# A change to a kernel

A Trainium2 kernel in raw Bass. Each change is traced through the code before it is run; then its result is given, and at the end why.

## The inputs

From the reference program:

~~~python
D_MODEL = 1024
BATCH = 1
SEQ = 512
DEPTH = 2
DA_HEADS = 8
DA_HEAD_DIM = 64
DA_WIDTH = DA_HEADS * 2 * DA_HEAD_DIM
SSD_WIDTH = D_MODEL
SSD_HEAD_DIM = 64
SSD_HEADS = SSD_WIDTH // SSD_HEAD_DIM
SSD_GROUPS = 2
SSD_STATE = 128
SSD_CONV = 4
SSD_CHUNK = 128
SSD_CONV_DIM = SSD_WIDTH + 2 * SSD_GROUPS * SSD_STATE
SW_HEADS = 16
SW_KV_HEADS = 2
SW_GQ = SW_HEADS // SW_KV_HEADS
SW_HEAD_DIM = 64
SW_WIDTH = SW_HEADS * SW_HEAD_DIM
SW_KV_WIDTH = SW_KV_HEADS * SW_HEAD_DIM
WINDOW = 128
Q_BLOCK = 128
EPS = 1e-5
N_EVEN = (DEPTH + 1) // 2
N_ODD = DEPTH // 2
EVEN_IN = 4 * DA_WIDTH + SSD_WIDTH + SSD_CONV_DIM + SSD_HEADS
EVEN_SPLITS = [DA_WIDTH, 2 * DA_WIDTH, 3 * DA_WIDTH, 4 * DA_WIDTH,
               4 * DA_WIDTH + SSD_WIDTH, 4 * DA_WIDTH + SSD_WIDTH + SSD_CONV_DIM]
ODD_IN = 2 * SW_WIDTH + 2 * SW_KV_WIDTH
ODD_SPLITS = [SW_WIDTH, SW_WIDTH + SW_KV_WIDTH, SW_WIDTH + 2 * SW_KV_WIDTH]
DEPTH_2 = 1
HEAD_DIM = 64
SB_HEADS = 4
DSA_HEADS = 4
NSA_HEADS = 4
def setup_inputs(seed=0):
    out = dict(first_inputs(seed))
    for name, value in second_inputs(seed + 1).items():
        if name != "x":
            out[name + "_2"] = value
    return out
def setup_inputs(seed=0):
    import zlib
    import numpy as np
    out = dict(_drawn_inputs(seed))
    spreads = {}
    factors = {'conv_b_a': 2.788,
     'ssd_norm_a': 3.955,
     'lambda_q1_a': 8.0,
     'lambda_k1_a': 8.0,
     'lambda_k2_a': 2.8,
     'subln_a': 6.812,
     'norm_c': 7.126,
     'b_in_c': 4.336,
     'cmp_pos_k_2': 8.0,
     'cmp_pos_v_2': 3.475,
     'norm_mem_q_2': 8.0,
     'norm_mem_kv_2': 6.816,
     'sinks_c': 4.913,
     'norm_ffn_2': 8.0}
    for name, (base, spread) in spreads.items():
        noise = np.random.default_rng([zlib.crc32(name.encode()), seed]).standard_normal(out[name].shape)
        drawn = base * np.exp(spread * noise) if base else spread * noise
        out[name] = __import__('jax').numpy.asarray(drawn.astype(out[name].dtype))
    for name, factor in factors.items():
        out[name] = (out[name] * factor).astype(out[name].dtype)
    return out
~~~

## The kernel

This version passes the check below. Parts that the changes do not touch are left out, as marked.

~~~python
import math
from contextlib import ExitStack
import concourse.bass as bass
import numpy as np
from concourse import mybir
F32 = mybir.dt.float32
F32R = mybir.dt.float32r
ALU = mybir.AluOpType
ACT = mybir.ActivationFunctionType
AXX = mybir.AxisListType.X
P = 128
D = 1024
S = 512
NT = S // P
KD = D // P
# ... lines 16 to 23 left out
NFF = FF // P
N_CMP = 31
EPS_A = 1e-5
EPS_B = 1e-6
# ... lines 28 to 48 left out
for _n, _w in [("dt_bias", 16), ("a_log", 16), ("d_skip", 16), ("sinks", 16), ("lq1", 64), ("lk1", 64),
               ("lq2", 64), ("lk2", 64)]:
    ROWS[_n] = (_at, _w)
# ... lines 52 to 58 stand in the diff
for _n, _c in STAGES:
    START[_n] = _at
    _at += _c
N_UNITS = _at
def build(nc, w_dram, x_dram, mem_dram, const_dram, cols_dram, rows_dram, big_dram, out_dram):
    ctx = ExitStack()
    with ctx:
# ... lines 66 to 69 left out
        def at(name, shape, dtype, place):
            return nc.alloc_sbuf_tensor_at(name, shape, dtype, offset=base + 4 * place)
# ... lines 72 to 78 left out
        LINE = 512
# ... lines 80 to 82 left out
        H_PLACE, HL_PLACE = take(KD * S, LINE), take(KD * S, LINE)
        h_hi = at("h_hi", [P, KD, S], F32R, H_PLACE)
        h_lo = at("h_lo", [P, KD, S], F32R, HL_PLACE)
        ARENA = take(26624, LINE)
# ... lines 87 to 89 left out
        scr = sb("scr", [P, 4096], LINE)
# ... lines 91 to 96 left out
        ps = ctx.enter_context(nc.psum_tensor("ps", [P, 8, 512], F32))
# ... lines 98 to 111 left out
        def col(name, i=0, n=1):
            a = COLS[name][0] + i
            return cols[:, a:a + n]
# ... lines 115 to 117 left out
        def part(a, shape):
# ... lines 119 to 125 left out
        ident = const("ident")
        ss = small[:, 0:64]
        ms = small[:, 64:128]
        rs = small[:, 128:192]
        neg_half = small[:, 192:256]
# ... lines 131 to 136 left out
        weights_used = lasting_sem("weights_used")
# ... lines 138 to 148 left out
        last_read = {}
        def cut_high(act, u):
            act.wait_ge(raw_loaded[u % RAW], 16 * (u // RAW + 1))
            if u in last_read:
                act.wait_ge(*last_read[u])
            elif u - CUT >= first_unit[0]:
                act.wait_ge(weights_used, u - CUT + 1)
            act.activation(cut_hi[:, u % CUT, :], raw[:, u % RAW, :], ACT.Copy).then_inc(hi_ready, 1)
# ... lines 157 to 160 left out
        def unit(pe, u):
            pe.wait_ge(lo_ready, u + 1)
            return cut_hi[:, u % CUT, :], cut_lo[:, u % CUT, :]
        def product(pe, out, left, right, start, stop):
            a = pe.matmul(out, left[0], right[0], start=start, stop=False)
            pe.matmul(out, left[0], right[1], start=False, stop=False)
            return a, pe.matmul(out, left[1], right[0], start=False, stop=stop)
# ... lines 168 to 205 left out
        class Part:
            cuts = 0
# ... lines 208 to 211 left out
            def pe(self, pe):
                pass
            def act(self, act):
                pass
            def dve(self, dve):
                pass
            def pool(self, pool):
                pass
# ... lines 220 to 231 left out
            def act(self, act):
                act.dma_start(consts[:, 0:P], const_dram[:, 0:P]).then_inc(const_loaded, 16)
                act.dma_start(cols[:, :], cols_dram).then_inc(small_loaded, 16)
                act.dma_start(rows[:, :], rows_dram.partition_broadcast(P)).then_inc(small_loaded, 16)
            def pe(self, pe):
                pe.wait_ge(const_loaded, 16)
            def dve(self, dve):
                dve.memset(neg_half, -0.5).then_inc(setup_chain, 1)
            def pool(self, pool):
                pool.wait_ge(setup_chain, 1)
        class Lambda(Part):
            def act(self, act):
                act.wait_ge(lam_dots, 2)
                act.activation(small[:, 334:336], small[:, 332:334], ACT.Exp).then_inc(lam_exps, 1)
                act.activation(small[:, 336:352], row("a_log"), ACT.Exp).then_inc(lam_exps, 1)
                act.wait_ge(tables_loaded, 16)
# ... lines 248 to 264 left out
            def pe(self, pe):
                pe.wait_ge(tables_loaded, 16)
        class Norm(Part):
# ... lines 268 to 276 left out
            def act(self, act):
                for t in range(self.nt):
                    if self.ready:
                        act.wait_ge(*self.ready(t))
                    act.activation(self.xs[:, t, :], self.src[:, t, :], ACT.Square, scale=D ** -0.5,
                                   accum_out=ss[:, t:t + 1])\
# ... lines 283 to 289 left out
                for k in range(KD):
                    act.wait_ge(self.turned, k + 1)
                    act.activation(h_hi[:, k, 0:self.n_tok], ps[:, k, 0:self.n_tok], ACT.Copy,
                                   scale=col(self.gain, k)).then_inc(self.out_hi, 1)
            def add_eps(self, dve, t):
                dve.wait_ge(self.squared, t + 1)
                dve.tensor_scalar(ms[:, t:t + 1], ss[:, t:t + 1], self.eps, None, ALU.add).then_inc(self.mean, 1)
            def scale(self, dve, t):
                dve.wait_ge(self.rooted, t + 1)
                dve.tensor_scalar(self.xs[:, t, :], self.src[:, t, :], rs[:, t:t + 1], None, ALU.mult)\
                   .then_inc(self.scaled, 1)
# ... lines 301 to 305 left out
            def dve(self, dve):
# ... lines 307 to 318 left out
                for k in range(KD):
                    dve.wait_ge(self.out_hi, k + 1)
                    dve.scalar_tensor_tensor(h_lo[:, k, 0:self.n_tok], ps[:, k, 0:self.n_tok], col(self.gain, k),
                                             h_hi[:, k, 0:self.n_tok].bitcast(F32), ALU.mult, ALU.subtract)\
                       .then_inc(self.out_lo, 1)
            def pool(self, pool):
                for t in range(self.nt):
                    pool.wait_ge(self.mean, t + 1)
                    pool.tensor_tensor(rs[:, t:t + 1], ms[:, t:t + 1], neg_half[:, 0:1], ALU.pow)\
                        .then_inc(self.rooted, 1)
            def pe(self, pe):
                if self.after:
                    pe.wait_ge(*self.after.banks_read())
                for t in range(self.nt):
                    pe.wait_ge(self.scaled, t + 1)
                    for k in range(KD):
                        last = pe.transpose(ps[:, k, t * P:(t + 1) * P], self.xs[:, t, k * P:(k + 1) * P], ident)
                        if t == self.nt - 1:
                            last.then_inc(self.turned, 1)
        class Projection(Part):
            def __init__(self, tag, stage, jobs, outs, nt=NT, banks=(0, 1, 2, 3, 4, 5, 6, 7), norm=None, low="dve", beside=None):
                self.done, self.out_act, self.out_dve = sem(tag + "_done"), sem(tag + "_out_act"), sem(tag + "_out_dve")
                self.u0, self.jobs, self.outs, self.nt, self.banks = START[stage], jobs, outs, nt, banks
                self.n = self.cuts = dict(STAGES)[stage]
                self.pe_turns, self.span = KD * len(jobs), None
                self.starts = []
                for j, job in enumerate(jobs):
# ... lines 346 to 352 stand in the diff
                    for _ in range(1 if job[0] == "F" else nt):
                        self.widths.append(nt * P if job[0] == "F" else job[1])
                        self.last_unit.append(u - 1)
                assert u == self.n and len(self.widths) == len(outs), (tag, u, self.n)
            def bank(self, i, n):
                return ps[:, self.banks[i % len(self.banks)], 0:n]
            def all_read(self, pe):
                for who, done in (("act", self.out_act), ("dve", self.out_dve)):
                    n = sum(o[0] == who for o in self.outs)
                    if n:
                        pe.wait_ge(done, n)
            def emptied(self, pe, i):
                n_banks = len(self.banks)
                j = max((j for j in range(i) if self.banks[j % n_banks] == self.banks[i % n_banks]), default=-1)
                if j >= 0:
                    who = self.outs[j][0]
                    n = sum(o[0] == who for o in self.outs[:j + 1])
                    pe.wait_ge(self.out_act if who == "act" else self.out_dve, n)
            def pe(self, pe):
                u, i, n_tok = self.u0, 0, self.nt * P
                for job in self.jobs:
                    if job[0] == "F":
                        self.emptied(pe, i)
                        w = unit(pe, u)
                        for k in range(KD):
# ... lines 378 to 381 left out
                            if k == 0 and u:
                                a.then_inc(weights_used, 1)
                            if k < KD - 1:
                                yield
                        z.then_inc(self.done, 1)
# ... lines 387 to 393 left out
                    for k in range(KD):
                        if k % bk == 0:
                            w = unit(pe, u)
                        for t in range(self.nt):
                            a, z = product(pe, self.bank(i + t, n),
                                           (h_hi[:, k, t * P:(t + 1) * P], h_lo[:, k, t * P:(t + 1) * P]),
                                           [v[:, (k % bk) * n:(k % bk + 1) * n] for v in w], k == 0, k == KD - 1)
                            if k % bk == 0 and t == 0 and u:
                                a.then_inc(weights_used, 1)
                            if k == KD - 1:
                                z.then_inc(self.done, 1)
                        if k % bk == bk - 1:
                            u += 1
                        yield
# ... lines 408 to 414 stand in the diff
                            continue
                        act.wait_ge(self.done, i + 1)
                        bank = self.bank(i, self.widths[i])
                        if what == "copy":
                            act.activation(dst, bank, ACT.Copy, scale=arg).then_inc(self.out_act, 1)
                        elif what == "silu":
# ... lines 421 to 426 stand in the diff
            def dve(self, dve):
                for f in range(self.n + 1):
                    if self.low == "dve" and f < self.n:
                        cut_low(dve, self.u0 + f + 1)
                    for i, (who, what, dst, arg) in enumerate(self.outs):
                        if who != "dve" or self.last_unit[i] != f - 1:
                            continue
                        dve.wait_ge(self.done, i + 1)
# ... lines 435 to 454 left out
            def pool(self, pool):
                if self.low == "pool":
                    for f in range(1, self.n + 1):
                        cut_low(pool, self.u0 + f)
# ... lines 459 to 467 left out
            def act(self, act):
                for k in range(1, self.nk):
                    cut_high(act, self.u0 + k)
# ... lines 471 to 513 left out
            def pe(self, pe):
                for k in range(self.nk):
                    for t in range(NT):
                        last = pe.transpose(ps[:, k, t * P:(t + 1) * P], self.src(t, k), ident)
                    last.then_inc(self.turned, 1)
# ... lines 519 to 545 left out
            def pool(self, pool):
                for k in range(self.nk if self.gate else 0):
                    pool.wait_ge(self.out_hi, k + 1)
                    pool.tensor_tensor(self.dst(k)[1], self.gate(k), self.dst(k)[0].bitcast(F32),
                                       ALU.subtract).then_inc(self.out_lo, 1)
# ... lines 551 to 556 left out
            def pe(self, pe):
                if self.by_dve is None:
                    self.projection.all_read(pe)
                else:
                    pe.wait_ge(self.projection.out_dve, self.by_dve)
# ... lines 562 to 564 left out
            def pe(self, pe):
                pe.wait_ge(*self.attention.outputs)
        def attend(tag, units, maps=1, fill=None, squares=None, lead=None):
# ... lines 568 to 578 left out
            def pe_turns(step):
# ... lines 580 to 586 left out
            scored, maxed, expd, mixed, turned, pT_out, valued, out_done, dve_chain, esunk, squared = (
                sem(tag + "_" + m) for m in names)
# ... lines 589 to 599 left out
            NMAX, DEN, RDEN, ESINK, RATIO = 300, 308, 316, 324, 354
            class Attention(Part):
                cuts = fills
                squares_done = squared, n
                def pool(self, pool):
                    if lead:
                        lead.pool(pool, fill)
                    elif fill:
                        fill.pool(pool)
# ... lines 609 to 643 left out
                def act(self, act):
# ... lines 645 to 647 left out
                    for step in range(n + (LAG + 2 if squares else 2)):
                        for _ in range(turns(step)):
                            next(filler, None)
                        if step < n:
# ... lines 652 to 656 left out
                            for m in range(maps):
                                whole = u["mask"] is None
                                last = act.activation(prob(i, m), score(i, m) if whole else prob(i, m), ACT.Exp,
                                                      bias=stat(NMAX, i, m), scale=1.0 if whole else -1.0,
                                                      accum_out=stat(DEN, i, m))
# ... lines 662 to 741 left out
        def attend_pairs(tag, units, width, fill=None, lead=None, rest=None):
# ... lines 743 to 758 left out
                sem(tag + "_" + m) for m in names)
# ... lines 760 to 771 left out
            NMAX, DEN, RDEN, ESINK = 300, 308, 316, 324
# ... lines 773 to 775 left out
                def pool(self, pool):
                    if lead:
                        lead.pool(pool, fill)
                    elif fill:
                        fill.pool(pool)
# ... lines 781 to 938 left out
        for tok, what in ((v_tok, "copy"), (z_tok, "silu")):
# ... lines 940 to 953 left out
        units = []
# ... lines 955 to 991 left out
        gates = GateFill()
# ... lines 993 to 1003 left out
            def pe(self, pe):
                for t in range(NT):
                    last = pe.transpose(ps[:, 0, t * 16:(t + 1) * 16], dt_T[0:16, t * P:(t + 1) * P],
                                        ident[0:16, 0:16])
                last.then_inc(dt_turned, 1)
                gates.pe_turns(pe, 16)
# ... lines 1010 to 1020 left out
            def pool(self, pool):
                cut_low(pool, fill_g.u0 + 1)
# ... lines 1023 to 1140 left out
            def pool(self, pool):
                cut_low(pool, fill_g.u0 + 2)
                pool.wait_ge(*turn_out(6))
                pool.wait_ge(*turn_out(7))
                times_dt(pool, NT - 1, xdt_pool)
                cut_low(pool, fill_g.u0 + 3)
                root_heads(pool)
# ... lines 1148 to 1475 left out
        HALVES = (slice(0, 64), slice(64, 128))
# ... lines 1477 to 1515 left out
            def act(self, act):
                act.wait_ge(values_turned, 1)
                act.activation(v_tok, ps[:, 7, :].rearrange("p (t d) -> p t d", t=NT), ACT.Copy)
            def pe(self, pe):
                pe.wait_ge(norm_c.out_lo, 8)
                pe.wait_ge(in_c.out_dve, 2)
                for t in range(NT):
                    last = pe.transpose(ps[:, 7, t * P:(t + 1) * P], v_once[:, t * P:(t + 1) * P], ident)
                last.then_inc(values_turned, 1)
                pe.wait_ge(keys_c, 96)
# ... lines 1526 to 1528 left out
        units = []
# ... lines 1530 to 1543 left out
        fill_c.span = len(units) + 2
# ... lines 1545 to 1557 left out
            def act(self, act):
                for t in range(NT):
                    act.wait_ge(*self.before.ready(t))
                    act.activation(scr[:, t * D:(t + 1) * D], x[:, t, :], ACT.Square, scale=D ** -0.5,
                                   accum_out=ss[:, 32 + t:33 + t])\
                       .then_inc(self.squared, 1)
            def pool(self, pool):
                for t in range(NT):
                    pool.wait_ge(self.mean, t + 1)
                    pool.tensor_tensor(rs[:, 32 + t:33 + t], ms[:, 32 + t:33 + t], neg_half[:, 0:1], ALU.pow)\
                        .then_inc(self.rooted, 1)
            def scale(self, dve, t):
                dve.wait_ge(self.rooted, t + 1)
                dve.scalar_tensor_tensor(x[:, t, :], x[:, t, :], rs[:, 32 + t:33 + t], big_row[:, :],
                                         ALU.mult, ALU.mult).then_inc(self.scaled, 1)
            def add_eps(self, dve, t):
                dve.wait_ge(self.squared, t + 1)
                dve.tensor_scalar(ms[:, 32 + t:33 + t], ss[:, 32 + t:33 + t], self.eps, None, ALU.add)\
                   .then_inc(self.mean, 1)
# ... lines 1577 to 1583 left out
            def dve(self, dve):
                self.add_eps(dve, NT - 1)
                self.scale(dve, NT - 1)
# ... lines 1587 to 1631 left out
            def scale(self, dve, t):
                dve.wait_ge(self.rooted, t + 1)
                dve.tensor_scalar(self.xs[:, t, :], self.xs[:, t, :], rs[:, t:t + 1], None, ALU.mult)\
                   .then_inc(self.scaled, 1)
# ... lines 1636 to 1663 left out
        ft = part(0, [15, S])
        tv = part(7680, [NT, 512])
        gm = part(9728, [24, S])
# ... lines 1667 to 1677 left out
        class Mixer(Part):
# ... lines 1679 to 1683 left out
            def scale(self, j):
                return 0.125 if TILES[j] in (0, 1, 4, 5, 11, 12) else 1.0
# ... lines 1686 to 1755 left out
            def turn(self, dve, j):
# ... lines 1757 to 1802 left out
        fill_m2 = Projection("in_m2", "in_m2", [("F",)] * 10,
# ... lines 1804 to 1816 left out
        class StickBreaking(Part):
            cuts = fill_m2.n
            def pool(self, pool):
                fill_m2.pool(pool)
# ... lines 1821 to 1906 left out
            def dve(self, dve):
                filler = fill_m2.dve(dve)
                def softplus(h):
# ... lines 1910 to 1918 left out
                    for b in range(NT):
                        dve.wait_ge(sb_hi, 4 * h + b + 1)
                        dve.tensor_tensor(spl(spl_lo, h, b, b), nab[:, b, b * P:S], spl(spl_hi, h, b, b).bitcast(F32),
                                          ALU.subtract).then_inc(sb_sp, 1)
# ... lines 1923 to 1938 left out
                for _ in filler:
                    pass
        sel = arena[:, 25088:26624]
        sel_at = (None, 0, 256, 640)
# ... lines 1943 to 1969 stand in the diff
                                   col("pos", half * 16, 16).unsqueeze(2).broadcast_to([P, 16, N_CMP]),
                                   ALU.add).then_inc(cm_blocks, 1)
        mem_x = part(5632, [2, D])
        mem_loaded = sem("mem_loaded")
        class Selection:
            span = 17
            costs = [w + 187 if r < P // 8 else w // 4 for w in (256, 384, 512) for r in range(P // 8 + 1)]
            def rounds(self, step):
                share = sum(self.costs) * min(step, self.span) // self.span
                return sum(sum(self.costs[:r + 1]) <= share for r in range(len(self.costs)))
# ... lines 1980 to 1987 stand in the diff
                    for h in range(4):
                        i = 4 * (t - 1) + h
                        hp = (h % 2) * 64
                        if i >= 6:
                            pe.wait_ge(ix_relu, i - 5)
                        elif i == 5:
                            pe.wait_ge(sb_out, 16)
                        pe.matmul(ps[:, i % 6, 0:w], ft[hp:hp + 64, 2 + h // 2, t * P:(t + 1) * P],
                                  ft[hp:hp + 64, 7, 0:w], start=True, stop=True).then_inc(ix_scored, 1)
# ... lines 1997 to 2000 left out
            def act(self, act, filler):
                act.wait_ge(norm_m.x_out, NT)
                act.dma_start(big_row[:, :], big_dram[1, :].partition_broadcast(P)).then_inc(big_loaded, 16)
                act.dma_start(mem_x, mem_dram.rearrange("(t p) d -> p t d", p=P)).then_inc(mem_loaded, 16)
# ... lines 2005 to 2011 left out
                for t in range(NT):
                    act.activation(tv[:, t, 452:464], tv[:, t, 452:464], ACT.Tanh, scale=0.5).then_inc(gates_done, 1)
# ... lines 2014 to 2048 left out
        units = []
        for j, (kt, vo) in enumerate(((8, 320), (9, 384))):
            for t in range(NT):
                w = (t + 1) * P
                for h in (0, 2):
                    units.append(dict(q=[token(ft[r, 4 + h // 2, :], t) for r in HALVES],
                                      k=[ft[r, kt, 0:w] for r in HALVES], w=w,
                                      mask=const("causal")[:, S - w:S], slope=[1.0, 1.0],
# ... lines 2057 to 2142 stand in the diff
                units.append(dict(q=[token(ft[r, h // 2, :], t) for r in HALVES], k=[ft[r, 6, 0:w] for r in HALVES],
                                  w=w, mask=selected(t) if t else const("causal")[:, S - w:S], slope=[1.0, 1.0],
                                  v=[[tv[:, b, 256:320]] * 2 for b in range(t + 1)],
# ... lines 2146 to 2152 stand in the diff
            sem(m) for m in cs_names)
        cs_flat, cs_turned_p = scr[:, 0:512], scr[:, 512:1024]
        cs_p = cs_flat.rearrange("p (i n) -> p i n", n=32)
        cs_p4 = cs_flat.rearrange("p (t h n) -> p t h n", t=NT, h=4)
        cs_max, cs_den = small[:, 816:832], small[:, 832:848]
        def per_row(a):
# ... lines 2159 to 2188 stand in the diff
                for t in range(NT):
                    last = pe.transpose(ps[:, 4, t * P:(t + 1) * P], cs_flat[:, t * P:(t + 1) * P], ident)
# ... lines 2191 to 2197 stand in the diff
                    if t % 2:
                        last.then_inc(cs_valued, 1)
# ... lines 2200 to 2218 stand in the diff
                    links[0] += 1
                    ins.then_inc(cs_chain, 1)
                    dve.wait_ge(cs_chain, links[0])
# ... lines 2222 to 2233 stand in the diff
                link(dve.tensor_scalar(cs_den, cs_den, 1e-30, None, ALU.max))
                link(dve.reciprocal(cs_den, cs_den))
                gate = tv[:, :, 452:464].rearrange("p t (h g) -> p t h g", g=3)[:, :, :, 0]
# ... lines 2237 to 2244 stand in the diff
                for i in range(2):
                    dve.wait_ge(cs_valued, i + 1)
                    dve.tensor_tensor(o_abc[:, 2 * i:2 * i + 2, 512:768], ps[:, 2 + i, :].rearrange("p (t d) -> p t d", t=2),
# ... lines 2248 to 2255 stand in the diff
        turn_o = Turn("om", lambda t, k: o_abc[:, t, k * P:(k + 1) * P],
# ... lines 2257 to 2259 left out
        m_sum = scr[:, 0:4096].rearrange("p (j s) -> p j s", j=8)
        m_new = part(6144, [4, S])
        class Up(Part):
            cuts, nk = 6, 8
            u0 = START["up"]
            out_lo = merged_lo
            def wait_bank(self, pe, b):
                pe.wait_ge(up_gated, 17 + b)
            def pe(self, pe):
                pe.wait_ge(turn_o.out_lo, 6)
                for i in range(24):
# ... lines 2271 to 2275 left out
                    for k in range(2):
# ... lines 2277 to 2279 left out
                        if j + k == 0:
                            a.then_inc(weights_used, 1)
# ... lines 2282 to 2313 left out
            def low(self, dve, j):
# ... lines 2315 to 2330 left out
        up = Up()
# ... lines 2332 to 2339 left out
        fill_q.span, fill_q.starts = 3, (0, KD - 1)
        units = []
# ... lines 2342 to 2359 left out
        class FeedForward(Part):
            done, silu, prod, hi, lo = (sem(m) for m in ("ff_done", "ff_silu", "ff_prod", "ff_hi", "ff_lo"))
            cuts = 2 * NFF
# ... lines 2363 to 2403 left out
        class GatedUnits:
            nk, out_lo = NFF, FeedForward.lo
# ... lines 2406 to 2445 left out
def kernel(**inputs):
# ... lines 2447 to 2450 left out
    def feature(w):
        for j in range(w.shape[1] // P):
            stream.append(w[:, j * P:(j + 1) * P].reshape(KD, P, P).transpose(1, 0, 2).reshape(P, UNIT))
# ... lines 2454 to 2477 left out
    names = ["q_a", 256, "k_a", 256, "v_a", 256, "q_b", 256, "k_b", 64, "v_b", 64, "q_idx", 256, "k_idx", 64,
             "w_idx", 4, "q_c", 256, "k_cmp", 64, "v_cmp", 64, "k_sel", 64, "v_sel", 64, "k_win", 64, "v_win", 64,
             "g_c", 12, "g_merge", 3072]
    p, at = {}, 0
    for name, n in zip(names[::2], names[1::2]):
        p[name] = w[:, at:at + n]
        at += n
    feature(np.concatenate([p["q_b"], p["q_idx"], p["q_c"], p["k_b"], p["k_idx"], p["k_sel"], p["k_win"],
# ... lines 2486 to 2495 stand in the diff
    for half in range(2):
# ... lines 2497 to 2500 left out
    feature(a["w_mem_q_2"][0])
# ... lines 2502 to 2534 left out
~~~

## The check

Each version is built for the chip and then run in the instruction-level simulator with its race detector on. The run must end, and the outputs must be finite and agree with the reference within bounds. A version can fail by a data race, a semaphore race, a deadlock, NaN or inf, wrong values, a read of memory that it has not written, or a refusal by the build. The simulator fills memory that was never written with NaN and refuses most reads of bytes that still belong to an earlier tile.

## Change 1, to the kernel above

~~~diff
--- before.py
+++ after.py
@@ -52,7 +52,7 @@
     _at += _w
 N_ROWS = _at
 STAGES = [("in_a", 33), ("in_a2", 12), ("in_a3", 8), ("out_a", 16), ("in_c", 10), ("in_c2", 8), ("out_c", 8), ("in_m", 17),
-          ("in_m2", 10), ("in_m3", 14), ("cmp", 4), ("mem_kv", 4), ("up", 6),
+          ("in_m2", 10), ("in_m3a", 3), ("cmp", 4), ("in_m3b", 11), ("mem_kv", 4), ("up", 6),
           ("out_m", 8), ("mem_q", 1), ("mem_q2", 1), ("mem_out", 2), ("ffn_in", 2 * NFF), ("ffn_out", NFF)]
 START = {}
 _at = 0
@@ -346,7 +346,7 @@
                     bk = KD if job[0] == "F" else job[2]
                     self.starts += range(KD * j, KD * (j + 1), bk)
                 self.norm, self.low, self.beside = norm, low, beside
-                self.widths, self.last_unit = [], []
+                self.widths, self.last_unit, self.out_first = [], [], False
                 u = 0
                 for job in jobs:
                     u += 1 if job[0] == "F" else KD // job[2]
@@ -408,7 +408,7 @@
                     i += self.nt
             def act(self, act):
                 for f in range(self.n + 1):
-                    if f < self.n:
+                    if f < self.n and not self.out_first:
                         cut_high(act, self.u0 + f + 1)
                     for i, (who, what, dst, arg) in enumerate(self.outs):
                         if who != "act" or self.last_unit[i] != f - 1:
@@ -421,6 +421,8 @@
                             act.activation(dst, bank, ACT.Silu).then_inc(self.out_act, 1)
                         elif what == "tanh":
                             act.activation(dst, bank, ACT.Tanh, scale=arg).then_inc(self.out_act, 1)
+                    if f < self.n and self.out_first:
+                        cut_high(act, self.u0 + f + 1)
                     if self.beside:
                         self.beside.later_act(act, f)
                     yield
@@ -1943,27 +1945,33 @@
         relu_at = ((), (0, 256, 512, 768), (1024, 1408, 1792, 2176), (2560, 3072, 3584, 0))
         ix_scored, ix_relu, ix_sum, ix_top, ix_sel, gate_m2 = (
             sem(m) for m in ("ix_scored", "ix_relu", "ix_sum", "ix_top", "ix_sel", "gate_m2"))
-        fill_m3 = Projection("in_m3", "in_m3", [("F",)] * 14,
-                             [("act", "tanh", gm[:, 10 + j, :], 0.5) for j in range(14)], banks=(6, 7), low="pool")
+        fill_m3a = Projection("in_m3a", "in_m3a", [("F",)] * 3,
+                              [("act", "tanh", gm[:, 10 + j, :], 0.5) for j in range(3)], banks=(6, 7), low="pool")
+        fill_m3b = Projection("in_m3b", "in_m3b", [("F",)] * 11,
+                              [("act", "tanh", gm[:, 13 + j, :], 0.5) for j in range(11)],
+                              banks=(6, 6, 7, 6, 7, 6, 7, 6, 7, 6, 7), low="pool")
+        fill_m3b.out_first = True
         def selected(t):
             return sel[:, sel_at[t]:sel_at[t] + (t + 1) * P]
         def relu_of(t, h):
             return scr[:, relu_at[t][h]:relu_at[t][h] + (t + 1) * P]
         blocks = part(1024, [32, 32])
-        block_hi = at("block_hi", [P, 32, 32], F32R, H_PLACE)
-        block_lo = at("block_lo", [P, 32, 32], F32R, HL_PLACE)
+        block_hi = at("block_hi", [P, 32, 64], F32R, ARENA + 17920)
+        block_lo = at("block_lo", [P, 32, 64], F32R, ARENA + 19968)
         hid_k = small[:, 848:880]
         hid_v4 = small[:, 400:528]
         kc_T = small[:, 528:560]
         vc_diag = small[:, 560:816]
-        gelued = at("gelued", [32, 256], F32, H_PLACE + 2048)[:, :]
+        gelued = at("gelued", [64, P], F32, ARENA + 1024)[:, :]
         cm_zero, cm_diag, cm_blocks, cm_hi, cm_lo, cm_hid, cm_gelu, cm_turned, cm_hidden, cm_two, cm_out = (
             sem(m) for m in ("cm_zero", "cm_diag", "cm_blocks", "cm_hi", "cm_lo", "cm_hid", "cm_gelu", "cm_turned",
                              "cm_hidden", "cm_two", "cm_out"))
         def make_blocks(pool):
             pool.wait_ge(ix_scored, 12)
             pool.memset(blocks, 0.0).then_inc(cm_zero, 1)
-            pool.wait_ge(cm_zero, 1)
+            for half in (block_hi, block_lo):
+                pool.memset(half[:, :, :].bitcast(F32), 0.0).then_inc(cm_zero, 1)
+            pool.wait_ge(cm_zero, 3)
             src = ft[:, 10, :].rearrange("p (n j) -> p j n", j=16)
             for half in range(2):
                 pool.tensor_tensor(blocks[:, half * 16:half * 16 + 16, 0:N_CMP], src[:, :, half:half + N_CMP],
@@ -1980,8 +1988,10 @@
             def pool(self, pool, fill):
                 for f in range(1, fill.n + 1):
                     cut_low(pool, fill.u0 + f)
-                    if f == 7:
+                    if f == 1:
                         make_blocks(pool)
+                    if f == 15:
+                        norm_kv.roots(pool)
             def pe(self, pe, filler):
                 for t in range(1, NT):
                     w = (t + 1) * P
@@ -2057,86 +2067,99 @@
                                       v=[[tv[:, b, vo:vo + 64]] * 2 for b in range(t + 1)],
                                       out=o_abc[:, t, 512 + h * 64:512 + (h + 2) * 64],
                                       gate=tv[:, t, 453 + j + 3 * h:457 + j + 3 * h:3], add=j == 1))
-        class Compression(Part):
-            n = cuts = 4
-            pe_turns = 32
-            u0 = START["cmp"]
+        class GatesAndBlocks(Part):
+            n = cuts = fill_m3a.n + 4 + fill_m3b.n
+            u0, u_cmp = fill_m3a.u0, START["cmp"]
+            pe_turns, span = KD * (fill_m3a.n + fill_m3b.n + 1), 26
+            plan = {8: "gates a", 16: "gates a", 18: "blocks high", 20: "blocks low", 24: "gates a, cut 1", 28: "cut 2",
+                    32: "cut 3", 36: "cut 4", 42: "gelu", 46: "hidden", 52: "out",
+                    84: "square 0", 92: "square 1", 100: "eps", 108: "scale 0", 116: "scale 1"}
+            plan.update({KD * (fill_m3a.n + 2 + f): "gates b" for f in range(1, fill_m3b.n)})
+            steps = sorted(plan)
+            starts = tuple(f - KD for f in steps)
             def pe(self, pe):
-                pe.wait_ge(cm_lo, 1)
+                yield from fill_m3a.pe(pe)
+                pe.wait_ge(fill_m3a.out_act, 2)
+                pe.wait_ge(cm_lo, 2)
                 for q in range(4):
-                    w = unit(pe, self.u0 + q)
+                    w = unit(pe, self.u_cmp + q)
                     for l in range(8):
-                        for j in range(2):
-                            rows_j = slice(j * 64, j * 64 + 64)
-                            a, z = product(pe, ps[0:32, 6 + j, 0:P],
-                                           (block_hi[rows_j, q * 8 + l, :], block_lo[rows_j, q * 8 + l, :]),
-                                           [v[rows_j, l * P:(l + 1) * P] for v in w], q + l == 0, q * 8 + l == 31)
-                            if l + j == 0:
-                                a.then_inc(weights_used, 1)
+                        a, z = product(pe, ps[0:64, 7, 0:P], (block_hi[:, q * 8 + l, :], block_lo[:, q * 8 + l, :]),
+                                       [v[:, l * P:(l + 1) * P] for v in w], q + l == 0, q * 8 + l == 31)
+                        if l == 0:
+                            a.then_inc(weights_used, 1)
                         if q * 8 + l == 31:
                             z.then_inc(cm_hid, 1)
-                        yield
-                pe.wait_ge(cm_gelu, 2)
-                for j in range(2):
-                    pe.transpose(ps[:, 6 + j, P:P + 32], gelued[:, j * P:(j + 1) * P], ident[0:32, 0:32])\
-                      .then_inc(cm_turned, 1)
-                pe.wait_ge(cm_hidden, 2)
-                pe.matmul(ps[:, 6, 0:32], col("w2", 0, P), hid_k, start=True, stop=True)
-                pe.matmul(ps[:, 7, 0:64], hid_v4, col("w2", P, 64), start=True, stop=True).then_inc(cm_two, 1)
+                        if l % 2:
+                            yield
+                pe.wait_ge(fill_m3a.out_act, 3)
+                gate_turns = fill_m3b.pe(pe)
+                for turn in range(KD * fill_m3b.n):
+                    if turn == 6:
+                        pe.wait_ge(cm_gelu, 1)
+                        pe.transpose(ps[:, 7, 256:320], gelued, ident[0:64, 0:64]).then_inc(cm_turned, 1)
+                    if turn == 12:
+                        pe.wait_ge(cm_hidden, 2)
+                        pe.matmul(ps[:, 7, 0:32], col("w2", 0, P), hid_k, start=True, stop=True)
+                        pe.matmul(ps[:, 7, 32:96], hid_v4, col("w2", P, 64), start=True, stop=True).then_inc(cm_two, 1)
+                    if turn == 2 * KD:
+                        pe.wait_ge(cm_out, 5)
+                    next(gate_turns)
+                    yield
             def act(self, act):
-                act.wait_ge(fill_m3.done, fill_m3.n)
-                act.wait_ge(cm_blocks, 2)
-                act.activation(block_hi[:, :, :], blocks, ACT.Copy).then_inc(cm_hi, 1)
+                gates_a, gates_b = fill_m3a.act(act), fill_m3b.act(act)
+                next(gates_a)
                 yield
-                yield
-                for q in range(1, 5):
-                    cut_high(act, self.u0 + q)
+                for f in self.steps:
+                    what = self.plan[f]
+                    if what.startswith("gates a"):
+                        next(gates_a)
+                    elif what == "gates b":
+                        next(gates_b)
+                    elif what == "blocks high":
+                        act.wait_ge(cm_blocks, 2)
+                        for j, r in enumerate(HALVES):
+                            act.activation(block_hi[r, :, 32 * j:32 * j + 32], blocks[r, :, :], ACT.Copy).then_inc(cm_hi, 1)
+                    elif what == "gelu":
+                        act.wait_ge(cm_hid, 1)
+                        act.activation(gelued, ps[0:64, 7, 0:P], ACT.Gelu_apprx_tanh).then_inc(cm_gelu, 1)
+                        next(gates_b)
+                    elif what.startswith("square"):
+                        norm_kv.square(act, int(what[-1]))
+                    if "cut" in what:
+                        cut_high(act, self.u_cmp + int(what[-1]))
                     yield
-                act.wait_ge(cm_hid, 1)
-                for j in range(2):
-                    act.activation(gelued[:, j * P:(j + 1) * P], ps[0:32, 6 + j, 0:P], ACT.Gelu_apprx_tanh)\
-                       .then_inc(cm_gelu, 1)
+                for _ in gates_b:
+                    pass
             def dve(self, dve):
                 dve.memset(vc_diag, 0.0).then_inc(cm_diag, 1)
                 yield
-                dve.wait_ge(cm_hi, 1)
-                dve.tensor_tensor(block_lo[:, :, :], blocks, block_hi[:, :, :].bitcast(F32), ALU.subtract)\
-                   .then_inc(cm_lo, 1)
-                for _ in range(5):
+                for f in self.steps:
+                    what = self.plan[f]
+                    if what == "blocks low":
+                        for j, r in enumerate(HALVES):
+                            dve.wait_ge(cm_hi, j + 1)
+                            dve.tensor_tensor(block_lo[r, :, 32 * j:32 * j + 32], blocks[r, :, :],
+                                              block_hi[r, :, 32 * j:32 * j + 32].bitcast(F32), ALU.subtract)\
+                               .then_inc(cm_lo, 1)
+                    elif what == "hidden":
+                        dve.wait_ge(cm_turned, 1)
+                        dve.tensor_copy(hid_k, ps[:, 7, 256:288]).then_inc(cm_hidden, 1)
+                        dve.tensor_copy(hid_v4.rearrange("p (h n) -> p h n", h=4),
+                                        ps[:, 7, 288:320].unsqueeze(1).broadcast_to([P, 4, 32])).then_inc(cm_hidden, 1)
+                    elif what == "out":
+                        dve.wait_ge(cm_two, 1)
+                        dve.tensor_copy(kc_T, ps[:, 7, 0:32]).then_inc(cm_out, 1)
+                        dve.wait_ge(cm_diag, 1)
+                        for h in range(4):
+                            rows_h = slice(32 * h, 32 * h + 32)
+                            dve.tensor_copy(vc_diag[rows_h, h * 64:(h + 1) * 64], ps[rows_h, 7, 32:96]).then_inc(cm_out, 1)
+                    elif what == "eps":
+                        for t in range(2):
+                            norm_kv.add_eps(dve, t)
+                    elif what.startswith("scale"):
+                        norm_kv.scale(dve, int(what[-1]))
                     yield
-                dve.wait_ge(cm_turned, 2)
-                dve.tensor_copy(hid_k, ps[:, 6, P:P + 32]).then_inc(cm_hidden, 1)
-                dve.tensor_copy(hid_v4.rearrange("p (h n) -> p h n", h=4),
-                                ps[:, 7, P:P + 32].unsqueeze(1).broadcast_to([P, 4, 32])).then_inc(cm_hidden, 1)
-                dve.wait_ge(cm_two, 1)
-                dve.tensor_copy(kc_T, ps[:, 6, 0:32]).then_inc(cm_out, 1)
-                dve.wait_ge(cm_diag, 1)
-                for h in range(4):
-                    rows_h = slice(32 * h, 32 * h + 32)
-                    dve.tensor_copy(vc_diag[rows_h, h * 64:(h + 1) * 64], ps[rows_h, 7, 0:64]).then_inc(cm_out, 1)
-        class GatesThenBlocks(Part):
-            n = cuts = fill_m3.n + Compression.n
-            u0, blocks, rest = fill_m3.u0, Compression(), 12
-            pe_turns, span = KD * (fill_m3.n - 1) + rest + Compression.pe_turns, None
-            starts = (*range(0, KD * (fill_m3.n - 1), KD), KD * (fill_m3.n - 1) + 2,
-                      KD * fill_m3.n, *range(KD * (fill_m3.n - 1) + rest, KD * (fill_m3.n - 1) + rest + Compression.pe_turns, KD))
-            def pe(self, pe):
-                yield from fill_m3.pe(pe)
-                for _ in range(self.rest):
-                    yield
-                yield from self.blocks.pe(pe)
-            def act(self, act):
-                gate_turns = fill_m3.act(act)
-                for _ in range(fill_m3.n):
-                    next(gate_turns)
-                    yield
-                for _ in gate_turns:
-                    pass
-                yield from self.blocks.act(act)
-            def dve(self, dve):
-                for _ in range(fill_m3.n):
-                    yield
-                yield from self.blocks.dve(dve)
         for t in range(NT):
             w = (t + 1) * P
             for h in (0, 2):
@@ -2146,7 +2169,7 @@
                                   out=o_abc[:, t, 256 + h * 64:256 + (h + 2) * 64]))
                 if t:
                     units[-1]["mask_ready"] = (ix_sel, t)
-        other_attentions = attend_pairs("swa", units, S, fill=GatesThenBlocks(), lead=Selection())
+        other_attentions = attend_pairs("swa", units, S, fill=GatesAndBlocks(), lead=Selection())
         cs_names = ["cs_scored", "cs_chain", "cs_shifted", "cs_exp", "cs_prob", "cs_turned", "cs_pT", "cs_valued",
                     "cs_out"]
         cs_scored, cs_chain, cs_shifted, cs_exp, cs_prob, cs_turned, cs_pT, cs_valued, cs_out = (
@@ -2159,30 +2182,63 @@
             return a.unsqueeze(2).broadcast_to([P, 16, 32])
         def per_tile(name):
             return const(name).rearrange("p (t n) -> p t n", t=NT).unsqueeze(2).broadcast_to([P, NT, 4, 32])
-        norm_kv = Norm("norm_kv", mem_x, 2, EPS_B, "norm_mem_kv", scr[:, 1024:3072].rearrange("p (t d) -> p t d", t=2),
-                       lambda t: (mem_loaded, 16))
+        class MemoryNorm(Norm):
+            def square(self, act, t):
+                act.wait_ge(mem_loaded, 16)
+                act.wait_ge(cm_turned, 1)
+                if t:
+                    act.wait_ge(self.squared, t)
+                act.activation(part(1024, [1, D])[:, 0, :], mem_x[:, t, :], ACT.Square, scale=D ** -0.5,
+                               accum_out=ss[:, t:t + 1]).then_inc(self.squared, 1)
+            def roots(self, pool):
+                for t in range(2):
+                    pool.wait_ge(self.mean, t + 1)
+                    pool.tensor_tensor(rs[:, t:t + 1], ms[:, t:t + 1], neg_half[:, 0:1], ALU.pow).then_inc(self.rooted, 1)
+            def pe(self, pe):
+                pe.wait_ge(self.scaled, 2)
+                for k in range(KD):
+                    if k == 5:
+                        pe.wait_ge(*other_attentions.outputs)
+                    if k == 6:
+                        pe.wait_ge(cs_shifted, 1)
+                    for t in range(2):
+                        last = pe.transpose(ps[:, k, t * P:(t + 1) * P], self.xs[:, t, k * P:(k + 1) * P], ident)
+                    last.then_inc(self.turned, 1)
+            def act(self, act):
+                for k in range(KD):
+                    act.wait_ge(self.turned, k + 1)
+                    act.activation(h_hi[:, k, 0:self.n_tok], ps[:, k, 0:self.n_tok], ACT.Copy,
+                                   scale=col(self.gain, k)).then_inc(self.out_hi, 1)
+            def dve(self, dve):
+                for k in range(KD):
+                    dve.wait_ge(self.out_hi, k + 1)
+                    dve.scalar_tensor_tensor(h_lo[:, k, 0:self.n_tok], ps[:, k, 0:self.n_tok], col(self.gain, k),
+                                             h_hi[:, k, 0:self.n_tok].bitcast(F32), ALU.mult, ALU.subtract)\
+                       .then_inc(self.out_lo, 1)
+        norm_kv = MemoryNorm("norm_kv", mem_x, 2, EPS_B, "norm_mem_kv", mem_x)
         mem_kT, mem_v = part(25088, [2, 256]), part(25600, [2, 256])
         fill_kv = Projection(
             "mem_kv", "mem_kv", [("F",)] * 2 + [("T", 256, 4)],
             [("act", "copy", mem_kT[:, 0, :], 1.0), ("dve", "copy", mem_kT[:, 1, :], 1.0),
              ("act", "copy", mem_v[:, 0, :], 1.0), ("dve", "copy", mem_v[:, 1, :], 1.0)], nt=2, banks=(0, 1, 5, 6),
-            norm=norm_kv)
+            norm=norm_kv, low="pool")
         class CompressedKeys(Part):
             cuts = fill_kv.n
+            def pool(self, pool):
+                fill_kv.pool(pool)
             def pe(self, pe):
                 filler = fill_kv.pe(pe)
                 def fill_unit():
                     for _ in range(KD):
                         next(filler)
-                pe.wait_ge(cm_out, 1)
+                pe.wait_ge(fill_m3b.out_act, fill_m3b.n)
                 for i in range(16):
                     t, h = i // 4, i % 4
                     hp = (h % 2) * 64
                     at_s = (2 * t + h // 2) * 32
-                    last = pe.matmul(ps[:, h % 2, at_s:at_s + 32], ft[hp:hp + 64, 4 + h // 2, t * P:(t + 1) * P],
+                    last = pe.matmul(ps[:, 6 + h % 2, at_s:at_s + 32], ft[hp:hp + 64, 4 + h // 2, t * P:(t + 1) * P],
                                      kc_T[hp:hp + 64, :], start=True, stop=True)
                 last.then_inc(cs_scored, 1)
-                pe.wait_ge(cs_shifted, 1)
                 norm_kv.pe(pe)
                 fill_unit()
                 pe.wait_ge(cs_prob, 1)
@@ -2191,7 +2247,6 @@
                 last.then_inc(cs_turned, 1)
                 fill_unit()
                 pe.wait_ge(cs_pT, 1)
-                pe.wait_ge(cm_out, 5)
                 for t in range(NT):
                     last = pe.matmul(ps[:, 2 + t // 2, t % 2 * 256:(t % 2 + 1) * 256],
                                      cs_turned_p[:, t * P:(t + 1) * P], vc_diag, start=True, stop=True)
@@ -2200,19 +2255,15 @@
                 for _ in filler:
                     pass
             def act(self, act):
-                norm, filler = norm_kv.act(act), fill_kv.act(act)
-                next(norm)
+                filler = fill_kv.act(act)
                 act.wait_ge(cs_shifted, 1)
                 act.activation(cs_flat, cs_flat, ACT.Exp).then_inc(cs_exp, 1)
                 next(filler)
-                for _ in norm:
-                    pass
+                norm_kv.act(act)
                 act.wait_ge(cs_turned, 1)
                 act.activation(cs_turned_p, ps[:, 4, :], ACT.Copy).then_inc(cs_pT, 1)
                 for _ in filler:
                     pass
-            def pool(self, pool):
-                norm_kv.pool(pool)
             def dve(self, dve):
                 links = [0]
                 def link(ins):
@@ -2222,12 +2273,10 @@
                 dve.wait_ge(cs_scored, 1)
                 for odd in range(2):
                     link(dve.tensor_tensor(cs_p4[:, :, odd::2, :],
-                                           ps[:, odd, 0:256].rearrange("p (t h n) -> p t h n", t=NT, h=2),
+                                           ps[:, 6 + odd, 0:256].rearrange("p (t h n) -> p t h n", t=NT, h=2),
                                            per_tile("cmp_neg")[:, :, 0:2, :], ALU.add))
                 link(dve.tensor_reduce(cs_max, cs_p, AXX, ALU.max))
                 dve.tensor_tensor(cs_p, cs_p, per_row(cs_max), ALU.subtract).then_inc(cs_shifted, 1)
-                norm = norm_kv.dve(dve)
-                next(norm)
                 dve.wait_ge(cs_exp, 1)
                 link(dve.tensor_tensor(cs_p4, cs_p4, per_tile("cmp01"), ALU.mult))
                 link(dve.tensor_reduce(cs_den, cs_p, AXX, ALU.add))
@@ -2237,8 +2286,7 @@
                 den4 = cs_den.rearrange("p (t h) -> p t h", t=NT)
                 link(dve.tensor_tensor(den4, den4, gate, ALU.mult))
                 dve.tensor_tensor(cs_p, cs_p, per_row(cs_den), ALU.mult).then_inc(cs_prob, 1)
-                for _ in norm:
-                    pass
+                norm_kv.dve(dve)
                 filler = fill_kv.dve(dve)
                 next(filler)
                 next(filler)
@@ -2248,8 +2296,8 @@
                                       o_abc[:, 2 * i:2 * i + 2, 512:768], ALU.add).then_inc(cs_out, 1)
                 for _ in filler:
                     pass
-        last_read[START["in_m3"] + 1] = fill_m2.done, fill_m2.n
-        last_read[START["mem_kv"] + 1] = cm_hid, 1
+        last_read[START["in_m3a"] + 1] = fill_m2.done, fill_m2.n
+        last_read[START["mem_kv"] + 1] = fill_m3b.done, fill_m3b.n
         run(StickBreaking(), other_attentions, CompressedKeys())
         o_parts = halves("o_abc", ARENA, ARENA + 3072, 6)
         recycle()
@@ -2486,10 +2534,11 @@
                             p["k_cmp"], p["v_cmp"], p["q_a"], p["k_a"]], 1))
     chunk(np.concatenate([p["v_a"], p["v_b"], p["v_sel"], p["v_win"], p["w_idx"], p["g_c"],
                           np.zeros((D, 48), np.float32)], 1), 512, 2)
-    feature(p["g_merge"])
+    feature(p["g_merge"][:, 0:13 * P])
     w1 = [a[n][0].reshape(4, 8, 64, P).transpose(0, 2, 1, 3).reshape(4, 64, UNIT) for n in ("cmp_w1_k_2", "cmp_w1_v_2")]
     for q in range(4):
         stream.append(np.concatenate([w1[0][q], w1[1][q]], 0))
+    feature(p["g_merge"][:, 13 * P:])
     kv = a["w_mem_kv_2"][0]
     feature(kv[:, 0:256])
     chunk(kv[:, 256:512], 256, 4)
~~~

### Trace

1. Hunks in order.
- STAGES: in_m3 (14) becomes in_m3a (3), cmp (4), in_m3b (11).
- Projection: `out_first` drains before cutting.
- Fills: m3a on banks 6, 7; m3b on 6, 6, 7, 6, 7…; `block_hi`/`block_lo` become [P,32,64] in the arena; `gelued` moves to arena word 1024; two new memsets on `cm_zero`.
- Selection.pool: blocks at f 1, `norm_kv.roots` at f 15.
- GatesAndBlocks: a plan replaces two classes; everything of cmp goes to bank 7.
- MemoryNorm: squares into arena 1024, scales `mem_x` in place, its own PE waits.
- CompressedKeys: scores in banks 6, 7; low cuts of mem_kv on the pool.
- `last_read` and the weight stream are reordered.

2. Stream. g_merge columns 0:13P are 10 m2 tiles plus 3 of m3a; then four w1 units, then 11 tiles. That is the order of STAGES. `gm[:, 10+j]` for j below 3 and `gm[:, 13+j]` for j below 11 cover rows 10..23. It agrees.

3. New addresses. `gm = part(9728, [24, S])` spans words 9728..22016. `block_hi` is 17920..19968 (gm rows 16..19), `block_lo` 19968..22016 (rows 20..23). Are gate results written over blocks still being read? Row 16 is m3b j=3, drained after `fill_m3b.done` 4. PE completes matmuls in program order (the Trainium skill's TensorE page), and the cmp products come before m3b; the activation engine has also waited for `cm_hid`. Closed. The memsets follow `pool.wait_ge(ix_scored, 12)`, which sits behind `pe.wait_ge(sb_out, 16)`, so stick breaking has finished.

4. Zero, high, low. `pool.wait_ge(cm_zero, 3)` covers three memsets before the adds; the activation engine waits `cm_blocks` 2 and writes rows 0:64 to columns 0:32 and rows 64:128 to columns 32:64; DVE waits `cm_hi` j+1; PE waits `cm_lo` 2. Off-diagonal columns are the memset zeros, so no unwritten bytes are read. The memset goes through a F32 bitcast of an F32R tensor; the Trainium skill does not say whether a producer check objects to that.

5. Mathematics of the block-diagonal product. lhsT [128,64], rhs [128,128] with k weights in rows 0:64 and v weights in 64:128: output rows 0:32 are k, 32:64 are v. `gelued` [64,128] transposed gives [128,64] at `ps[:, 7, 256:320]`; `hid_k` takes 256:288, `hid_v4` takes 288:320. Correct halves. `gelued` (words 1024..1152) overlies `blocks` (1024..2048); its write waits `cm_hid`, which follows `cm_lo` and so the last read of blocks. The square scratch 1024..2048 waits `cm_turned` 1. Both ordered.

6. Bank 7. m3a job 1 used it: `pe.wait_ge(fill_m3a.out_act, 2)` precedes cmp. The transpose waits `cm_gelu`, the second layer waits `cm_hidden` 2, DVE reads after `cm_two`. m3b job 2 is the first gate in bank 7, at turn 16, where `pe.wait_ge(cm_out, 5)` stands (1 for `kc_T` plus 4). Job 0 in bank 6 waits m3a.out_act 3; job 1, bank 6 again, gets `emptied` j=0, out_act 1; job 3 finds j=1. No PE write meets a reader.

7. Turn counts. PE has 24 + 16 + 88 = 128 turns, while `pe_turns` is 120. The removed class had 156 against 148: the same first eight turns apart. That makes the plan's keys, with `f - KD`, real PE turns. Act: initial cut u0+1; key 8 drains job 0 and cuts u0+2; 16 drains job 1 and cuts cmp 0; 24 drains job 2 and cuts cmp 1; 36 cuts cmp 4, which is m3b 0; 42 gelu and cut m3b 1; 48..120 are f=1..10; the tail drains job 10. f=10 cuts mem_kv 0. Every unit is cut once, in order, and no fixed key collides with 48, 56, …, 120.

8. Deadlock? PE turn 46 needs gelu of key 42; turn 52 needs DVE key 46; turn 56 needs key 52. Job 1 at turn 48 needs the drain of key 48, which needs only turn 47, and `out_first` puts that drain before the cut of m3b 2, which needs job 1 started. With the old order that cut would wait for PE and PE for the drain; the flag breaks it. Key 24's cut of cmp 1 waits for cmp 0's first matmul, whose needs (keys 16, 20) are earlier. The pool stops in make_blocks after u0+1; the scoring it awaits is in the lead and depends on no later unit in the printed lines. At f=15 it waits for `mean` of key 100; it next owes u0+16, m3b job 9, at turn 112. Margin remains. The pacing function is left out.

9. MemoryNorm. `mem_x` is DMA-loaded, `square` waits `mem_loaded` 16; `add_eps` waits squared, `roots` waits mean, `scale` waits rooted, transposes wait scaled 2. In-place scaling thus follows the squares' read. The constructor drops the `ready` argument; the base tests `if self.ready`, consistent with an optional argument, though the signature is left out.

10. Do norm transposes meet attention readers? Previously `scaled` came late on DVE; now it is early. Score and turned banks are drained for the value products that PE itself waited on, if the layout is as usual; for bank 5 stands `pe.wait_ge(*other_attentions.outputs)`, and for 6 and 7 `cs_shifted`. The bank layout of attend_pairs is left out; the deliberate k=5 wait matches outputs in bank 5. The scores in 6, 7 wait for out_act 11, and `cm_out` 5 was already met by PE for `kc_T`.

11. `h_hi` is rewritten by norm_kv.act after `turned`, behind all m3b matmuls. `last_read[mem_kv+1]` = m3b.done 11: that unit's slot previously held m3b job 10. Right.

12. Low cuts on the pool: mem_kv 1..4 by `fill_kv.pool`, which has no yield; mem_kv 0 is f=18 of Selection. DVE skips them since `low` is "pool". `lo_ready` then passes to another engine at up 1, in the next `run`.

13. The small columns: `vc_diag` (560:816) is now cleared at the first DVE turn and `hid_v4` (400:528) is written about turn 46, while selection rounds still run. Whether selection uses those columns is in left-out lines; nothing printed shows it.

14. Weighing: no fault found in printed lines. The riskiest new access is the cmp second layer sharing bank 7 with the gates, closed by `pe.wait_ge(cm_out, 5)`. Residual risk lies in left-out bank and column layouts, where a data race would appear first. The forecast is a pass.

Verdict before the run: it passes the check (chance of passing: 75 in 100).

### Result

The version passed the check. It also gave the right result on a Trainium2 chip.

## Why change 1 passed

A near version read memory that it had not written, or went out of bounds:

~~~text
RuntimeError: Attempt to read data for sbuf tensor block_hi_8015 (id: 33) accessed memory that's potentially conflicting with
  - arena_54 (line 71, 
~~~

From that version to this one:

~~~diff
--- before.py
+++ after.py
@@ -347,5 +347,5 @@
                     self.starts += range(KD * j, KD * (j + 1), bk)
                 self.norm, self.low, self.beside = norm, low, beside
-                self.widths, self.last_unit = [], []
+                self.widths, self.last_unit, self.out_first = [], [], False
                 u = 0
                 for job in jobs:
@@ -409,5 +409,5 @@
             def act(self, act):
                 for f in range(self.n + 1):
-                    if f < self.n:
+                    if f < self.n and not self.out_first:
                         cut_high(act, self.u0 + f + 1)
                     for i, (who, what, dst, arg) in enumerate(self.outs):
@@ -422,4 +422,6 @@
                         elif what == "tanh":
                             act.activation(dst, bank, ACT.Tanh, scale=arg).then_inc(self.out_act, 1)
+                    if f < self.n and self.out_first:
+                        cut_high(act, self.u0 + f + 1)
                     if self.beside:
                         self.beside.later_act(act, f)
@@ -1949,4 +1951,5 @@
                               [("act", "tanh", gm[:, 13 + j, :], 0.5) for j in range(11)],
                               banks=(6, 6, 7, 6, 7, 6, 7, 6, 7, 6, 7), low="pool")
+        fill_m3b.out_first = True
         def selected(t):
             return sel[:, sel_at[t]:sel_at[t] + (t + 1) * P]
@@ -1956,5 +1959,4 @@
         block_hi = at("block_hi", [P, 32, 64], F32R, ARENA + 17920)
         block_lo = at("block_lo", [P, 32, 64], F32R, ARENA + 19968)
-        both_blocks = part(17920, [64, 64])
         hid_k = small[:, 848:880]
         hid_v4 = small[:, 400:528]
@@ -1968,6 +1970,7 @@
             pool.wait_ge(ix_scored, 12)
             pool.memset(blocks, 0.0).then_inc(cm_zero, 1)
-            pool.memset(both_blocks, 0.0).then_inc(cm_zero, 1)
-            pool.wait_ge(cm_zero, 2)
+            for half in (block_hi, block_lo):
+                pool.memset(half[:, :, :].bitcast(F32), 0.0).then_inc(cm_zero, 1)
+            pool.wait_ge(cm_zero, 3)
             src = ft[:, 10, :].rearrange("p (n j) -> p j n", j=16)
             for half in range(2):
@@ -2219,7 +2222,9 @@
             [("act", "copy", mem_kT[:, 0, :], 1.0), ("dve", "copy", mem_kT[:, 1, :], 1.0),
              ("act", "copy", mem_v[:, 0, :], 1.0), ("dve", "copy", mem_v[:, 1, :], 1.0)], nt=2, banks=(0, 1, 5, 6),
-            norm=norm_kv)
+            norm=norm_kv, low="pool")
         class CompressedKeys(Part):
             cuts = fill_kv.n
+            def pool(self, pool):
+                fill_kv.pool(pool)
             def pe(self, pe):
                 filler = fill_kv.pe(pe)
~~~

The easiest place to break is the off-diagonal half of `block_hi` and `block_lo`. The activation engine writes only `block_hi[r, :, 32 * j:32 * j + 32]`, DVE the same columns of `block_lo`. Yet the product takes `block_hi[:, q * 8 + l, :]`: all 128 rows, 64 columns. The other half must be zeros written under those names.

This version does that: `pool.memset(half[:, :, :].bitcast(F32), 0.0)` for each tensor, then `pool.wait_ge(cm_zero, 3)`. The chain `cm_blocks`, `cm_hi`, `cm_lo` carries that order to PE.

The near version zeroed the same words, 17920 to 22016, as `both_blocks = part(17920, [64, 64])`, presumably a view of the arena. Half of `block_hi` was then last written as arena data. The message names a read of `block_hi` "potentially conflicting with" `arena_54`; the reader, likely the cmp matmul, is not named. The deciding rule is the check's: most reads of bytes that still belong to an earlier tile are refused. On a chip the zeros would lie at the same addresses; the near version there is not run.

Bank 7 holds through `cm_gelu`, `cm_hidden` and `pe.wait_ge(cm_out, 5)`. The near version stopped at its memory error, so its run shows nothing about `out_first` or `low="pool"`.

The trace in hindsight. Step 4 decided it: "Off-diagonal columns are the memset zeros". It did not spell out that the memset must go through `block_hi` and `block_lo` rather than an arena view, which is the rule the near version broke; the last step ranked bank 7 above it. The pass settles step 4's doubt about a F32 memset of F32R tensors. Steps 8 (pacing), 9 (signature), 10 (attention banks) and 13 (selection's columns) rested on left-out lines; the pass shows no failure from them. Recounted and right: 128 PE turns against `pe_turns` 120, 156 against 148 before, keys 48 to 120, gm rows 16 to 23, `cm_out` 5.

To carry over. When a tensor placed over an arena is only partly written by its producers but read whole, check that the remaining bytes are initialised through that tensor's own name, with the read ordered after it, and not through an arena view of the same address.
